# A change to a kernel

A Trainium2 kernel in raw Bass. Each change is traced through the code before it is run; then its result is given, and at the end why.

## The inputs

From the reference program:

~~~python
D_MODEL = 1024
BATCH = 1
SEQ = 256
DEPTH = 1
CHUNK = 64
N_HEADS_A = 16
HEAD_A = D_MODEL // N_HEADS_A
WIDTH_A = N_HEADS_A * HEAD_A
D_DECAY_LORA = 64
D_AAA_LORA = 64
D_GATE_LORA = 160
GN_EPS = 64e-5
SPLITS_A = (WIDTH_A, WIDTH_A, WIDTH_A, D_DECAY_LORA, D_AAA_LORA, D_GATE_LORA)
COLS_A = sum(SPLITS_A)
GMLP_CHUNK = 2 * CHUNK
N_GROUPS_B = 8
GROUP_B = 128
WIDTH_B = N_GROUPS_B * GROUP_B
LN_EPS = 1e-5
N_BRANCHES = 2
IN_COLS = COLS_A + 2 * WIDTH_B + N_BRANCHES * D_MODEL
N_EXPERTS = 32
TOP_K = 4
D_FF_EXPERT = D_MODEL
SWIGLU_LIMIT = 7.0
SWIGLU_ALPHA = 1.702
MOE_BLOCK = 128
RMS_EPS = 1e-5
kernel_name = "hybrid_rwkv7_gmlp_gated_moe_block"
_drawn_inputs = setup_inputs
def setup_inputs(seed: int = 0) -> dict:
    key = jax.random.key(seed)
    ks = jax.random.split(key, 32)
    L, D = DEPTH, D_MODEL
    f32 = jnp.float32
    def nrm(k, shape, scale):
        return jax.random.normal(k, shape, f32) * scale
    return {
        "x": jax.random.normal(ks[0], (BATCH, SEQ, D), f32),
        "norm1_g": 1.0 + nrm(ks[1], (L, D), 0.05),
        "w_in": nrm(ks[2], (L, D, IN_COLS), D ** -0.5),
        "b_gate": nrm(ks[3], (L, N_BRANCHES * D), 0.1),
        "time_mix": jax.random.uniform(ks[4], (L, COLS_A), f32),
        "w_decay_up": nrm(ks[5], (L, D_DECAY_LORA, WIDTH_A), D_DECAY_LORA ** -0.5),
        "w0": jax.random.uniform(ks[6], (L, WIDTH_A), f32, minval=-5.0, maxval=-1.0),
        "a_up": nrm(ks[7], (L, D_AAA_LORA, WIDTH_A), D_AAA_LORA ** -0.5),
        "a0": nrm(ks[8], (L, WIDTH_A), 0.1),
        "g_up": nrm(ks[9], (L, D_GATE_LORA, WIDTH_A), D_GATE_LORA ** -0.5),
        "k_k": 0.85 + nrm(ks[10], (L, WIDTH_A), 0.05),
        "k_a": 1.0 + nrm(ks[11], (L, WIDTH_A), 0.05),
        "r_k": nrm(ks[12], (L, WIDTH_A), 0.1),
        "gn_w": 1.0 + nrm(ks[13], (L, WIDTH_A), 0.05),
        "gn_b": nrm(ks[14], (L, WIDTH_A), 0.02),
        "ln_v_g": 1.0 + nrm(ks[15], (L, WIDTH_B), 0.05),
        "ln_v_b": nrm(ks[16], (L, WIDTH_B), 0.02),
        "w_spatial": nrm(ks[17], (L, N_GROUPS_B, GMLP_CHUNK, GMLP_CHUNK), GMLP_CHUNK ** -0.5),
        "b_spatial": 1.0 + nrm(ks[18], (L, N_GROUPS_B, GMLP_CHUNK), 0.1),
        "w_out": nrm(ks[19], (L, D, D), D ** -0.5),
        "norm2_g": 1.0 + nrm(ks[20], (L, D), 0.05),
        "w_router": nrm(ks[21], (L, D, N_EXPERTS), D ** -0.5),
        "b_router": nrm(ks[22], (L, N_EXPERTS), 0.01),
        "w_gate_up": nrm(ks[23], (L, N_EXPERTS, D, 2 * D_FF_EXPERT), D ** -0.5),
        "b_gate_up": nrm(ks[24], (L, N_EXPERTS, 2 * D_FF_EXPERT), 0.02),
        "w_down": nrm(ks[25], (L, N_EXPERTS, D_FF_EXPERT, D), D_FF_EXPERT ** -0.5),
        "b_down": nrm(ks[26], (L, N_EXPERTS, D), 0.02),
        "norm_f_g": 1.0 + nrm(ks[27], (D,), 0.05),
    }
def setup_inputs(seed=0):
    import zlib
    import numpy as np
    out = dict(_drawn_inputs(seed))
    spreads = {}
    factors = {'a0': 2.706, 'gn_b': 3.046, 'ln_v_b': 4.28, 'b_gate_up': 5.598, 'b_down': 6.461}
    for name, (base, spread) in spreads.items():
        noise = np.random.default_rng([zlib.crc32(name.encode()), seed]).standard_normal(out[name].shape)
        drawn = base * np.exp(spread * noise) if base else spread * noise
        out[name] = __import__('jax').numpy.asarray(drawn.astype(out[name].dtype))
    for name, factor in factors.items():
        out[name] = (out[name] * factor).astype(out[name].dtype)
    return out
~~~

## The kernel

This version passes the check below. Parts that the changes do not touch are left out, as marked.

~~~python
import numpy as np
import concourse.bass as bass
from concourse import mybir
from contextlib import ExitStack
T, D = 256, 1024
P = 128
KT = D // P
TB = T // P
HEADS, HD = 16, 64
CH = 64
NCH = T // CH
PAIRS = HEADS * NCH
# ... lines 13 to 19 left out
SLOTS = 64
# ... lines 21 to 32 left out
for _name, _n in (("vectors", HEAD), ("ident", P), ("before", P), ("ones", P), ("iota_slot", 2 * SLOTS), ("iota_exp", EXPERTS),
# ... lines 34 to 73 left out
def constants(vectors):
# ... lines 75 to 89 left out
    put("iota_slot", 1.0 + (np.arange(2 * SLOTS) % SLOTS)[None, :])
# ... lines 91 to 94 left out
def build(nc, cst, x, xt, w_in, w_decay_up, a_up, g_up, ln_v_g, ln_v_b, w_spatial, b_spatial, w_out, w_router, b_router,
# ... lines 96 to 98 left out
    V, S, G, E = nc.vector, nc.scalar, nc.gpsimd, nc.tensor
    MUL, ADD, SUB = ALU.mult, ALU.add, ALU.subtract
    ctx = ExitStack()
    with ctx:
# ... lines 103 to 121 left out
        xacc = keep.take("xacc", TB * D)
        small = keep.take("small", 512)
# ... lines 124 to 182 left out
        HALF = D // 2
# ... lines 184 to 191 left out
        oh = [m4.take(f"oh{b}", TB * 2 * SLOTS) for b in range(2)]
        biases = at("biases", FRONT + 24 * KB, D)
        bgu, bd = biases[0:2 * EXPERTS, :], biases[2 * EXPERTS:3 * EXPERTS, :]
        ysl = at("ysl", FRONT + 5888, HALF)
# ... lines 196 to 204 left out
        gc = m4.take("gc", HALF)
        acts = gc
        oht = [m4.take(f"oht{b}", T) for b in range(2)]
        nf = m4.take("nf", D)
        wr = at("wr", FRONT + 28 * KB, KT * EXPERTS)
        xT = [xacc[:, b * D:(b + 1) * D] for b in range(2)]
        m4 = Map(FRONT + 61 * KB, END)
        uc, sgm = (m4.take(n, HALF) for n in ("uc", "sgm"))
        og = [m4.take(f"og{b}", TB * P) for b in range(2)]
        aT = m4.take("aT", HALF)
        mask, posm, gate = (m4.take(n, TB * EXPERTS) for n in ("mask", "posm", "gate"))
        lg, el = (small[:, 336 + i * TB * EXPERTS:336 + (i + 1) * TB * EXPERTS] for i in range(2))
        npass = m4.take("npass", 8, i32)
# ... lines 218 to 224 left out
        ps = ctx.enter_context(nc.psum_tensor("ps", [P, 8 * 512], fp32))
        def bank(b, lo=0, n=512, parts=slice(0, P)):
            return ps[parts, 512 * b + lo:512 * b + lo + n]
# ... lines 228 to 230 left out
        names = ("act_ready aff_in at_done at_out b0_ready b_in bk_out bonus_done bv_ready cst_in csum_ready dec_ready "
                 "dvec_ready e_out eps_ready f_done f_out feat_ready fin_ready first_half ga_done ga_half ga_ready gate_made "
                 "gate_ready gb_used gc_ready gl_done gn_log gram_done gram_out gt_ps gt_ready gu_in gu_read h_ready head_in "
                 "kaff_ready kp_ready kr_ready lanes_done lanes_ld lanes_st late_in lg_done ln_mean ln_root ln_var lo_act "
                 "mT_ready mT_rest m_ready mask_ready mixed neg_max nf_in nf_ps nf_spread npass_ready nrm_done nrm_log nrm_out "
                 "o_out og_ready oh_ready oht_done oht_out ones_set out_done pieces_read plast_out pos_done pos_moved proj_done "
                 "pv_done q_ready r_done r_out rd_ready rk_done rn_ready rs_ps rs_ready s_done s_out sc_done sig_done sk_done "
                 "sp_done sp_out sq_ready ss_ready stored sumsq sumsq_rest third_stored tk_done tr_done turned_in u_done u_out "
                 "ug_ready up_done up_sig upw_in v_out var_done vc_out vn_ready w1_done w1_out wo_read wr_ready ws_in wst_ready "
                 "x1_ready x21_done x21_out x2_ps x_in x_rest_in x_root x_st xrms xt_half xt_in xt_out y_done y_out yk_done "
                 "yn_ready ys_done ysl_out ysq_out z_copied ").split()
        sm = {n: sem(n) for n in names}
# ... lines 243 to 317 left out
        def more_passes(eng, one_pass):
            with eng.register("more_passes") as count:
                def read_count():
                    eng.wait_ge(sm["npass_ready"], 1)
                    eng.reg_load(count, npass[0:1, 0:1])
                one_pass(0, read_count)
                with eng.If_ne(count, 1):
                    last = eng.value_load(npass[0:1, 0:1], min_val=1, max_val=T // SLOTS)
# ... lines 326 to 339 left out
        def _(sp):
# ... lines 341 to 344 left out
            sp.dma_start(xacc[:, 0:D], x[0, 0:P, :]).then_inc(sm["x_in"], 16)
            for i in range(2):
                sp.dma_start(xT0[:, i * half:(i + 1) * half], xt[:, i * half:(i + 1) * half]).then_inc(sm["turned_in"], 16)
            for n, (c0, w) in enumerate(A_COLS):
                if n >= 8:
                    sp.wait_ge(sm["proj_done"], n - 7)
                if n == 0:
                    for i in range(2):
                        sp.dma_start(unit(0)[:, 512 * i:512 * (i + 1)], w_in_block("a", 0)[:, 512 * i:512 * (i + 1)]).then_inc(sm["first_half"] if i == 0 else unit_sem("a", 0), 16)
                    continue
                if n == 2:
                    sp.dma_start(cs_[:, HEAD + P:], cst[:, HEAD + P:]).then_inc(sm["cst_in"], 16)
                sp.dma_start(unit(n % 8)[:, 0:KT * w], w_in_block("a", n)).then_inc(unit_sem("a", n), 16)
            for n in range(2):
                sp.wait_ge(sm["proj_done"], NA - 3 if n == 0 else NA)
                sp.dma_start(unit(4 - 4 * n, 4), w_in_block("v", n)).then_inc(unit_sem("v", n), 16)
            for j in range(len(F_LOADS)):
                if j < 4:
                    sp.wait_ge(sm["pv_done"], 2 * (j // 2) + 2)
                else:
                    sp.wait_ge(sm["f_done"], 2 * (j - 4) + 2)
                sp.dma_start(unit((2 * j + 4) % 8, 2), w_in_block("f", j)).then_inc(unit_sem("f", j), 16)
            def out_weights(*ks):
                for k in ks:
                    sp.wait_ge(sm["f_done"], 2 * (8 + k // 2) + 2)
                    sp.dma_start(unit((k + 4) % 8), w_out[0, k * P:(k + 1) * P, :]).then_inc(unit_sem("o", k), 16)
# ... lines 371 to 377 left out
            def load(n, lo, hi, full):
                sp.dma_start(ring[slot_of(n)][:, lo:hi], pieces[n][:, lo:hi]).then_inc(full, 16)
# ... lines 380 to 387 left out
            sp.wait_ge(sm["y_done"], 2)
            load_part(0, 0)
            out_weights(2, 3, 4, 5)
            sp.wait_ge(sm["y_done"], 3)
            load_part(0, 1)
            out_weights(6, 7)
            sp.wait_ge(sm["gl_done"], KT)
            load_part(2, 0)
            sp.wait_ge(sm["y_done"], NCH)
            load_part(1, 0)
            load_part(1, 1)
            load_part(3, 0)
            sp.wait_ge(sm["m_ready"], KT * NCH)
            load_part(2, 1)
            sp.wait_ge(sm["wo_read"], 1)
            load_part(4, 0)
            sp.wait_ge(sm["wo_read"], 2)
            load_part(4, 1)
            sp.wait_ge(sm["out_done"], 2 * TB)
            load_part(3, 1)
            load_part(4, 2)
            def weights(p, read_count=None):
                for n in range(RING if read_count is not None else 0, PIECES):
                    if read_count is not None and n == PIECES // 2:
                        read_count()
                    reader = (p, n - RING) if n >= RING else (p - 1, max(range(n, PIECES, RING)))
                    if n < IN_HALVES:
                        for i, (lo, hi) in enumerate(eighths(n)):
                            sp.wait_ge(sm["pieces_read"], quarters_read(*reader, hi // 2))
                            load_part(n, i)
                    else:
                        sp.wait_ge(sm["pieces_read"], quarters_read(*reader))
                        if n in TAIL_PARTS:
                            load_tail(n)
# ... lines 422 to 431 stand in the diff
            pool.wait_ge(sm["h_ready"], 1)
            pool.dma_start(upw[0:LORA, :], w_decay_up[0]).then_inc(sm["upw_in"], 16)
            pool.dma_start(upw[LORA:P, :], a_up[0]).then_inc(sm["upw_in"], 16)
            pool.wait_ge(sm["up_done"], KT)
            pool.dma_start(bsp[:, :], b_spatial[0].rearrange("g i -> (g i)").partition_broadcast(P)).then_inc(sm["aff_in"], 16)
            pool.wait_ge(sm["feat_ready"], KT)
            pool.dma_start(wsr[:, :], w_spatial).then_inc(sm["ws_in"], 16)
            pool.dma_start(lng[:, :], ln_v_g[0].partition_broadcast(P)).then_inc(sm["aff_in"], 16)
            pool.dma_start(lnb[:, :], ln_v_b[0].partition_broadcast(P)).then_inc(sm["aff_in"], 16)
            pool.wait_ge(sm["x_st"], 16)
            pool.dma_start(gu1[:, :], g_up[0, 0:P, :]).then_inc(sm["gu_in"], 16)
            for i in range(2):
                pool.dma_start(gu2[32 * i:32 * i + 32, :], g_up[0, P:GLORA, :]).then_inc(sm["gu_in"], 16)
            pool.wait_ge(sm["sp_out"], GROUPS)
            pool.wait_ge(sm["x21_out"], 2)
            pool.dma_start(wr[:, :].rearrange("p (h j n) -> p h j n", h=2, j=4),
                           w_router[0].rearrange("(h p j) n -> p h j n", h=2, j=4)).then_inc(sm["late_in"], 16)
            pool.dma_start(br[:, :], b_router[0].partition_broadcast(P)).then_inc(sm["late_in"], 16)
            pool.dma_start(bd, b_down[0]).then_inc(sm["b_in"], 16)
            for q in range(2):
                pool.dma_start(bgu[32 * q:32 * q + 32, :], b_gate_up[0, :, D * q:D * (q + 1)]).then_inc(sm["b_in"], 16)
            pool.wait_ge(sm["lg_done"], TB)
            pool.dma_start(nf[0:1, :], norm_f_g.rearrange("(o n) -> o n", o=1)).then_inc(sm["nf_in"], 16)
        @block.scalar
        def _(act):
            act_ = S.activation
            own = Own(act)
            act.dma_start(xacc[:, D:2 * D], x[0, P:T, :]).then_inc(sm["x_rest_in"], 16)
            act.dma_start(cs_[:, 0:HEAD + P], cst[:, 0:HEAD + P]).then_inc(sm["head_in"], 16)
            act.wait_ge(sm["eps_ready"], 1)
            act_(small[:, 63:64], small[:, 60:61], ACT.Sqrt).then_inc(sm["xrms"], 1)
            own("xrms")
            act.wait_ge(sm["x_in"], 16)
            act_(xj[0][:, :], xacc[:, 0:D], ACT.Square, accum_out=small[:, 0:1]).then_inc(sm["sumsq"], 1)
            own("sumsq")
            for tb in range(TB):
                if tb:
                    act.wait_ge(sm["sumsq_rest"], 1)
                act_(small[:, 2 + tb:3 + tb], small[:, tb:tb + 1], ACT.Sqrt, scale=1.0 / D, bias=small[:, 60:61]).then_inc(sm["x_root"], 1)
            def unshifted(n, dst, rows=P):
# ... lines 472 to 475 left out
                act_(dst[r, :], proj_slot(n)[r, :], ACT.Identity, scale=dvec[r, m_:m_ + 1]).then_inc(sm["z_copied"], 1)
# ... lines 477 to 490 left out
            for c in range(KT):
# ... lines 492 to 496 left out
                act_(sqb[c % 2][:, :], zk[:, c * T:(c + 1) * T], ACT.Square, scale=vcol("k_k", c)).then_inc(sm["sq_ready"], 1)
            def log_norms(c0, c1):
                act.wait_ge(sm["nrm_out"], c1)
                act_(nk[:, c0 * T:c1 * T], nk[:, c0 * T:c1 * T], ACT.Ln).then_inc(sm["nrm_log"], 1)
                own("nrm_log")
            def inverse_norm(c):
                act_(nk[:, c * T:(c + 1) * T], nk[:, c * T:(c + 1) * T], ACT.Exp, scale=-0.5).then_inc(sm["rn_ready"], 1)
            log_norms(0, KT - 2)
            inverse_norm(0)
            def turned_copies(c):
                act.wait_ge(sm["tr_done"], c + 1)
                act_(BK_v[:, c, 0, :, :], by_q(bank(6, 0, T)), ACT.Copy).then_inc(sm["bk_out"], 1)
                act.wait_ge(sm["tk_done"], c + 1)
                act_(BK_v[:, c, 1, :, :], by_q(bank(7, 0, T)), ACT.Copy).then_inc(sm["vc_out"], 1)
                act_(VC_v[:, :, c, :], by_q(bank(6, T, T)), ACT.Copy).then_inc(sm["vc_out"], 1)
            for c in range(KT):
# ... lines 513 to 517 left out
                act_(kaff[b][:, :], sa[:, c * T:(c + 1) * T], ACT.Identity, scale=vcol("k_a", c), bias=dvec[:, MIXES + c:MIXES + c + 1]).then_inc(sm["kaff_ready"], 1)
# ... lines 519 to 524 left out
                act_(dec_at(b, 1), by_q(csum[:, :]), ACT.Exp, scale=-KAPPA).then_inc(sm["dec_ready"], 1)
                act_(inv[b][:, :], csum[:, :], ACT.Exp, scale=KAPPA).then_inc(sm["dec_ready"], 1)
# ... lines 527 to 531 left out
                act_(plast[:, c * NCH:(c + 1) * NCH], dec[b][:, CH:NCH * (CH + 1):CH + 1], ACT.Copy).then_inc(sm["plast_out"], 1)
# ... lines 533 to 538 left out
            def value_gelu(m_):
                n, tb = m_ // 2, m_ % 2
                act.wait_ge(sm["pv_done"], m_ + 1)
                act_(vsb[:, tb * D + 512 * n:tb * D + 512 * n + 512], bank(m_), ACT.Gelu, accum_out=small[:, 320 + 2 * n + tb:321 + 2 * n + tb]).then_inc(sm["v_out"], 1)
# ... lines 543 to 568 left out
            for tb in range(TB):
                act.wait_ge(sm["ln_mean"], 2)
                act_(squares[:, :], vsb[:, tb * D:(tb + 1) * D], ACT.Square, bias=small[:, 324 + tb:325 + tb], accum_out=small[:, 326 + tb:327 + tb]).then_inc(sm["ln_var"], 1)
                own("ln_var")
# ... lines 573 to 584 left out
            act_(small[:, 328:330], small[:, 326:328], ACT.Sqrt, scale=1.0 / D, bias=small[:, 61:62]).then_inc(sm["ln_root"], 1)
# ... lines 586 to 588 left out
            act_(xw[32:64, :], ps[32:64, 4 * 512:6 * 512], ACT.Copy).then_inc(sm["w1_out"], 1)
            gate_sigmoid(tile_no("b", 4))
            act.wait_ge(sm["x21_done"], 1)
            act_(GBs[0:32, :, 32:64], ps[0:32, 6 * 512:8 * 512].rearrange("p (s n) -> p s n", s=SYS), ACT.Copy).then_inc(sm["x21_out"], 1)
            gate_sigmoid(tile_no("b", 5))
            def inverse_deviation(q):
# ... lines 595 to 597 left out
                act_(rd[:, :], bank(3), ACT.Ln, scale=1.0 / HD, bias=small[:, 62:63]).then_inc(sm["gn_log"], 1)
                own("gn_log")
                act_(rd[:, :], rd[:, :], ACT.Exp, scale=-0.5).then_inc(sm["rd_ready"], 1)
            for q in range(NCH):
                act.wait_ge(sm["r_done"], q + 1)
                act_(rb[:, :], bank(4), ACT.Copy).then_inc(sm["r_out"], 1)
# ... lines 604 to 611 left out
                if q == NCH - 1:
                    act_(small[:, 63:64], small[:, 62:63], ACT.Ln)
                act.wait_ge(sm["y_done"], q + 1)
                act_(ysq[:, :], bank(7), ACT.Square).then_inc(sm["ysq_out"], 1)
                if q < NCH - 1:
                    act_(yn[q][:, :], bank(7), ACT.Copy).then_inc(sm["y_out"], 1)
# ... lines 618 to 620 left out
            def x2_square(tb, half):
                act.wait_ge(sm["o_out"], 2 * tb + half + 1)
                act_(aT[:, :], x2p[:, tb * D + HALF * half:tb * D + HALF * (half + 1)], ACT.Square,
                     accum_out=small[:, 20 + 2 * tb + half:21 + 2 * tb + half]).then_inc(sm["sumsq"], 1)
                own("sumsq")
            def x2_root(tb):
                act.wait_ge(sm["ss_ready"], tb + 1)
                act_(small[:, 28 + tb:29 + tb], small[:, 21 + 2 * tb:22 + 2 * tb], ACT.Sqrt, scale=1.0 / D, bias=small[:, 26 + tb:27 + tb]).then_inc(sm["xrms"], 1)
                own("xrms")
            def exponent(tb):
                act.wait_ge(sm["neg_max"], tb + 1)
                e_ = slice(tb * EXPERTS, (tb + 1) * EXPERTS)
                act_(el[:, e_], lg[:, e_], ACT.Exp, bias=small[:, 30 + tb:31 + tb]).then_inc(sm["e_out"], 1)
                own("e_out")
            mT_v = mT[:, :].rearrange("p (k t) -> p k t", k=KT)
# ... lines 636 to 639 left out
            act_(mT_v[:, :, 0:P], ps[:, 4 * 512:6 * 512].rearrange("p (k t) -> p k t", k=KT), ACT.Copy).then_inc(sm["mT_ready"], 1)
            own("mT_ready")
            act.wait_ge(sm["x2_ps"], 3)
            act_(mT_v[:, 0:4, P:T], bank(4).rearrange("p (k t) -> p k t", k=4), ACT.Copy).then_inc(sm["mT_ready"], 1)
            own("mT_ready")
# ... lines 645 to 649 left out
            def last_slots_out(p):
                act.wait_ge(sm["pieces_read"], quarters_read(p, PIECES - 1))
                b, slots = dn_place(LAST)
                act_(slots[:, :], bank(b), ACT.Copy).then_inc(sm["ysl_out"], 1)
            def slots_out(p, e):
                act.wait_ge(sm["pieces_read"], quarters_read(p, dn_piece(e)))
                act_(ysl[:, :], bank(DN_BANK), ACT.Copy).then_inc(sm["ysl_out"], 1)
            def moe(p, read_count=None):
                if read_count is None:
                    last_slots_out(p - 1)
                for e in range(EXPERTS + 1):
                    if 2 <= e < EXPERTS:
                        slots_out(p, e - 2)
                    if e >= 1:
                        act.wait_ge(sm["oht_done"], after(p, e))
                        act_(oht[(e - 1) % 2][:, :], bank(MISC_BANK, 0, T), ACT.Copy).then_inc(sm["oht_out"], 1)
                        act.wait_ge(sm["at_done"], after(p, e))
                        b, turned = at_place(e - 1)
                        act_(turned[:, :], bank(b), ACT.Copy).then_inc(sm["at_out"], 1)
                    if e == EXPERTS:
                        slots_out(p, e - 2)
                    if e == WHOLE and read_count is not None:
                        act.wait_ge(sm["gt_ps"], TB)
                        act_(gt[64:96, :], bank(MISC_BANK, 0, T, slice(64, 96)), ACT.Copy).then_inc(sm["gt_ready"], 1)
                    if e in SPREAD and read_count is not None:
                        half = SPREAD.index(e)
                        act.wait_ge(sm["nf_ps"], half + 1)
                        act_(nf[:, HALF * half:HALF * (half + 1)], bank(MISC_BANK), ACT.Copy).then_inc(sm["nf_spread"], 1)
                    if e < EXPERTS:
                        act.wait_ge(sm["gc_ready"], after(p, e + 1))
                        act_(sgm[:, :], gc[:, :], ACT.Sigmoid, scale=ALPHA).then_inc(sm["sig_done"], 1)
                    if e == EXPERTS and read_count is not None:
                        read_count()
            more_passes(act, moe)
            act_(small[:, 63:64], small[:, 60:61], ACT.Sqrt).then_inc(sm["xrms"], 1)
            own("xrms")
            done = act.value_load(npass[0:1, 0:1], min_val=1, max_val=T // SLOTS)
            last_slots_out(done - 1)
            for tb in range(TB):
                act.wait_ge(sm["sc_done"], done * TB + tb)
                act_(x2p[:, 0:D], ps[:, 2 * tb * 512:(2 * tb + 2) * 512], ACT.Square, accum_out=small[:, 20 + tb:21 + tb]).then_inc(sm["sumsq"], 1)
# ... lines 691 to 698 stand in the diff
            link, own = Chain(dve, dve_chain), Own(dve)
            link(V.memset(small[:, 60:61], RMS_EPS))
            link(V.memset(small[:, 61:62], LN_EPS))
            V.memset(small[:, 62:63], GN_EPS).then_inc(sm["eps_ready"], 1)
            own("eps_ready")
            for b in range(2):
                V.memset(dec[b][:, 0:NCH * (CH + 1):CH + 1], 1.0).then_inc(sm["ones_set"], 1)
            dve.wait_ge(sm["x_rest_in"], 16)
            V.scalar_tensor_tensor(xj[1][:, :], xacc[:, D:2 * D], 1.0, xacc[:, D:2 * D], MUL, MUL, accum_out=small[:, 1:2]).then_inc(sm["sumsq_rest"], 1)
            for tb in range(TB):
                dve.wait_ge(sm["x_root"], tb + 1)
                V.reciprocal(small[:, 4 + tb:5 + tb], small[:, 2 + tb:3 + tb]).then_inc(sm["rs_ready"], 1)
            dve.wait_ge(sm["head_in"], 16)
            dve.wait_ge(sm["turned_in"], 32)
            dve.wait_ge(sm["rs_ps"], TB)
            for k in range(KT):
                c_ = slice(k * T, (k + 1) * T)
                V.scalar_tensor_tensor(hT[:, c_], xT0[:, c_], vcol("norm1", k), bank(4, 0, T), MUL, MUL).then_inc(sm["h_ready"], 1)
            first = VEC["mix_r"][0]
            V.tensor_scalar(dvec[:, 0:MIXES], vec[:, first:first + MIXES], -1.0, 1.0, MUL, ADD).then_inc(sm["dvec_ready"], 1)
            first = VEC["k_a"][0]
            V.tensor_scalar(dvec[:, MIXES:MIXES + KT], vec[:, first:first + KT], -1.0, 1.0, MUL, ADD).then_inc(sm["dvec_ready"], 1)
            def mix(n, dst, col, rows=P):
                dve.wait_ge(sm["z_copied"], n + 1)
                r = slice(0, rows)
                V.scalar_tensor_tensor(dst[r, 1:T], proj_slot(n)[r, 0:T - 1], col[r, :], dst[r, 1:T], MUL, ADD).then_inc(sm["mixed"], 1)
            for i in range(3):
                mix(i, zl[i], vcol("mix_lora", i), 64 if i == 2 else P)
            def square_norm(c):
                dve.wait_ge(sm["nrm_done"], c + 1)
                V.tensor_scalar(nk[:, c * T:(c + 1) * T], bank(6, 0, T), 1e-24, None, ALU.max).then_inc(sm["nrm_out"], 1)
            for c in range(KT):
                mix(KEYS + c, zk[:, c * T:(c + 1) * T], vcol("mix_k", c))
                if c:
# ... lines 733 to 782 left out
            link(V.memset(xl[:, :], 0.0))
            link(V.memset(xl[:, 0:1024:33], 1.0))
# ... lines 785 to 787 left out
            for s in range(31):
                n, m_ = s + 1, 31 - s
                pr = prod[:, 0:n * m_].rearrange("p (n t) -> p n t", n=n)
                link(V.tensor_tensor(pr, xl_v[:, 0:n, s].unsqueeze(2).to_broadcast([P, n, m_]),
# ... lines 792 to 795 left out
                else:
                    link(last)
                if s == 12:
                    dve.wait_ge(sm["v_out"], 4)
                    link(V.tensor_tensor(small[:, 324:326], small[:, 320:322], small[:, 322:324], ADD))
                    V.tensor_scalar(small[:, 324:326], small[:, 324:326], -1.0 / D, None, MUL).then_inc(sm["ln_mean"], 2)
            def normed_values(tb):
                v_ = vsb[:, tb * D:(tb + 1) * D]
                link(V.tensor_scalar(v_, v_, small[:, 324 + tb:325 + tb], small[:, 330 + tb:331 + tb], ADD, MUL))
                link(V.tensor_tensor(v_, v_, lng[:, :], MUL))
                V.tensor_tensor(v_, v_, lnb[:, :], ADD).then_inc(sm["vn_ready"], 1)
            def spatial_gate(g):
                dve.wait_ge(sm["sp_done"], g + 1)
                link(V.tensor_tensor(t1[:, 256 * (g % 2):256 * (g % 2) + T].rearrange("p (b i) -> p b i", b=TB),
# ... lines 810 to 819 left out
            def gate_a(c):
                dve.wait_ge(sm["f_out"], tile_no("a", c) + 1)
                dve.wait_ge(sm["gl_done"], c + 1)
                link(V.tensor_tensor(GA_v[:, c, :], bank(2 + c % 2, 0, T), sga[c % 2][:, :], MUL))
                link(V.scalar_tensor_tensor(XM_v[:, c, :], XM_v[:, c, :], vcol("gn_b", c), GA_v[:, c, :], ADD, MUL))
# ... lines 825 to 833 left out
            link(V.reciprocal(small[:, 330:332], small[:, 328:330]))
# ... lines 835 to 853 left out
            def state(q):
# ... lines 855 to 860 left out
                else:
                    link(V.tensor_tensor(new[:, :], bank(6), old[:, :], ADD))
# ... lines 863 to 869 left out
            def merged(q, cs):
                dve.wait_ge(sm["yn_ready"], q + 1)
                y_, x_, g_ = by_c(yn[q][:, :])[:, cs, :], XM_v[:, cs, token_cols(q)], GA_v[:, cs, token_cols(q)]
                link(V.tensor_tensor(y_, y_, g_, MUL))
# ... lines 874 to 900 left out
            link(V.tensor_tensor(by_c(t1[:, :]), by_c(bank(7)), GA_v[:, :, token_cols(last)], MUL))
            merged(2, slice(0, KT))
            dve.wait_ge(sm["rd_ready"], NCH)
            link(V.tensor_tensor(t1[:, :], rd[:, :], t1[:, :], MUL))
            V.tensor_tensor(XM_v[:, :, token_cols(last)], XM_v[:, :, token_cols(last)], by_c(t1[:, :]), ADD).then_inc(sm["m_ready"], KT)
            def x2(tb, half):
                dve.wait_ge(sm["out_done"], 2 * tb + half + 1)
                c_ = slice(tb * D + HALF * half, tb * D + HALF * (half + 1))
                V.tensor_tensor(x2p[:, c_], xacc[:, c_], bank(2 * tb + half), ADD).then_inc(sm["o_out"], 1)
                own("o_out")
            def half_mean(tb):
                dve.wait_ge(sm["sumsq"], 2 * tb + 2)
                V.tensor_scalar(small[:, 26 + tb:27 + tb], small[:, 20 + 2 * tb:21 + 2 * tb], 1.0 / D, RMS_EPS, MUL, ADD).then_inc(sm["ss_ready"], 1)
            def inverse_rms(tb):
                dve.wait_ge(sm["xrms"], 2 + tb)
                link(V.reciprocal(small[:, 24 + tb:25 + tb], small[:, 28 + tb:29 + tb]))
            def top4(tb):
# ... lines 918 to 920 left out
                link(V.scalar_tensor_tensor(lg[:, e_], bank(6 + tb, 0, EXPERTS), small[:, 24 + tb:25 + tb], br[:, :], MUL, ADD))
                link(V.max(m8, lg[:, e_]))
                link(V.max_index(i8, m8, lg[:, e_]))
                link(V.tensor_copy(f8, i8))
                pk = picked[:, :].rearrange("p (e k) -> p e k", k=TOPK)
                link(V.tensor_tensor(pk, C("iota_exp").unsqueeze(2).to_broadcast([P, EXPERTS, TOPK]),
                                     f8[:, 0:TOPK].unsqueeze(1).to_broadcast([P, EXPERTS, TOPK]), ALU.is_equal))
                V.tensor_reduce(mask[:, e_], pk, AX.X, ADD).then_inc(sm["mask_ready"], 1)
                V.tensor_scalar(small[:, 30 + tb:31 + tb], m8[:, 0:1], -1.0, None, MUL).then_inc(sm["neg_max"], 1)
                own("mask_ready")
            def positions(tb):
                e_ = slice(tb * EXPERTS, (tb + 1) * EXPERTS)
                dve.wait_ge(sm["pos_done"], tb + 1)
                link(V.scalar_tensor_tensor(posm[:, e_], bank(6, 64 + tb * EXPERTS, EXPERTS), 1.0, mask[:, e_], ADD, MUL))
            def gates(tb):
                e_ = slice(tb * EXPERTS, (tb + 1) * EXPERTS)
                dve.wait_ge(sm["e_out"], tb + 1)
                link(V.tensor_tensor(el[:, e_], el[:, e_], mask[:, e_], MUL))
                link(V.tensor_reduce(small[:, 32 + tb:33 + tb], el[:, e_], AX.X, ADD))
                link(V.reciprocal(small[:, 34 + tb:35 + tb], small[:, 32 + tb:33 + tb]))
                V.tensor_scalar(gate[:, e_], el[:, e_], small[:, 34 + tb:35 + tb], None, MUL).then_inc(sm["gate_ready"], 1)
            def slots_of(pair, tb):
                for i in range(2):
                    e = 2 * pair + i
                    col = tb * EXPERTS + e
                    c0 = tb * 2 * SLOTS + i * SLOTS
                    last = V.tensor_scalar(oh[pair % 2][:, c0:c0 + SLOTS], C("iota_slot")[:, 0:SLOTS], posm[:, col:col + 1], small[:, 24 + tb:25 + tb],
                                           ALU.is_equal, MUL)
                last.then_inc(sm["oh_ready"], 1)
            def passes():
                link(V.reduce_max(small[:, 40:41], bank(MISC_BANK, 0, EXPERTS), AX.X))
                link(V.tensor_scalar(small[:, 41:42], small[:, 40:41], SLOTS + 0.5, 1.0, ALU.is_gt, ADD))
                for k in range(2, T // SLOTS):
                    link(V.scalar_tensor_tensor(small[:, 41:42], small[:, 40:41], k * SLOTS + 0.5, small[:, 41:42], ALU.is_gt, ADD))
                V.tensor_copy(npass[:, 0:1], small[:, 41:42]).then_inc(sm["npass_ready"], 1)
            mT_v = mT[:, :].rearrange("p (k t) -> p k t", k=KT)
            by_k = lambda a: a.rearrange("p (k t) -> p k t", t=2 * SLOTS)
            x2(0, 0)
            x2(0, 1)
            half_mean(0)
            inverse_rms(0)
            dve.wait_ge(sm["late_in"], 32)
            V.tensor_tensor(wr[:, :].rearrange("p (k n) -> p k n", k=KT), wr[:, :].rearrange("p (k n) -> p k n", k=KT),
                            vec[:, VROWS:VROWS + KT].unsqueeze(2).to_broadcast([P, KT, EXPERTS]), MUL).then_inc(sm["wr_ready"], 1)
            top4(0)
# ... lines 966 to 972 stand in the diff
            inverse_rms(1)
            top4(1)
            positions(1)
            slots_of(0, 1)
            def gathered(p, pair, half, b):
                dve.wait_ge(sm["ga_done"], p * EXPERTS + 2 * pair + half + 1)
                r = VROWS + 4 * half
                V.tensor_tensor(by_k(xT[pair % 2])[:, 4 * half:4 * half + 4, :], by_k(bank(b)),
                                vec[:, r:r + 4].unsqueeze(2).to_broadcast([P, 4, 2 * SLOTS]), MUL).then_inc(sm["xt_out"], 1)
            def first_gathered(k):
                if k % 4:
                    dve.wait_ge(sm["ga_done"], k // 4 + 1)
                else:
                    dve.wait_ge(sm["ga_half"], k // 4 + 1)
                r = VROWS + k
                V.tensor_tensor(by_k(xT[0])[:, k:k + 2, :], bank(FIRST_BANKS[k // 2], 0, T).rearrange("p (k t) -> p k t", k=2),
                                vec[:, r:r + 2].unsqueeze(2).to_broadcast([P, 2, 2 * SLOTS]), MUL).then_inc(sm["xt_out" if k % 4 else "xt_half"], 1)
            def weighted_slots(e):
                for tb in range(TB):
                    i = tb * EXPERTS + e
                    last = V.tensor_scalar(og[e % 2][:, tb * P:(tb + 1) * P], C("iota_slot"), posm[:, i:i + 1], gate[:, i:i + 1],
                                           ALU.is_equal, MUL)
                last.then_inc(sm["og_ready"], 1)
            def moe(p, read_count=None):
                if read_count is None:
                    dve.wait_ge(sm["ga_done"], after(p, 0))
                    dve.wait_ge(sm["oht_done"], after(p, 0))
                    V.tensor_scalar(posm[:, :], posm[:, :], float(-SLOTS), None, ADD).then_inc(sm["pos_moved"], 1)
                    dve.wait_ge(sm["pos_moved"], p)
                    slots_of(0, 0)
                    slots_of(0, 1)
                if read_count is None:
                    gathered(p, 0, 0, MISC_BANK)
                    gathered(p, 0, 1, DN_BANK)
                else:
                    for k in range(0, KT, 2):
                        first_gathered(k)
                    gates(0)
                    gates(1)
                    dve.wait_ge(sm["gate_ready"], 2)
                for e in range(EXPERTS):
                    pair = e // 2 + 1
                    if e >= 2:
                        dve.wait_ge(sm["oht_done"], after(p, e - 1))
                    weighted_slots(e)
                    if pair < EXPERTS // 2:
                        if e % 2 == 0:
                            if pair >= 2:
                                dve.wait_ge(sm["ga_done"], p * EXPERTS + 2 * pair - 2)
                            for tb in range(TB):
                                slots_of(pair, tb)
                        else:
                            gathered(p, pair, 0, MISC_BANK)
                            gathered(p, pair, 1, MISC_BANK)
                    if e == 2 and read_count is not None:
                        dve.wait_ge(sm["pos_done"], 3)
                        passes()
                    dve.wait_ge(sm["pieces_read"], quarters_read(p, gu_piece(e, 1)))
                    pairs = ps[:, GU_BANK * 512:(GU_BANK + 2) * 512].rearrange("p (f two) -> p two f", two=2)
                    V.tensor_scalar(gc[:, :], pairs[:, 0, :], LIMIT, None, ALU.min).then_inc(sm["gc_ready"], 1)
                    V.tensor_scalar(uc[:, :], pairs[:, 1, :], LIMIT, -LIMIT, ALU.min, ALU.max).then_inc(sm["gu_read"], 1)
                    dve.wait_ge(sm["gu_read"], after(p, e + 1))
                    V.scalar_tensor_tensor(uc[:, :], uc[:, :], 1.0, gc[:, :], ADD, MUL).then_inc(sm["ug_ready"], 1)
                    dve.wait_ge(sm["ug_ready"], after(p, e + 1))
                    dve.wait_ge(sm["sig_done"], after(p, e + 1))
                    by_row = lambda t: t[:, :].rearrange("q (p r) -> q p r", r=4)
                    V.tensor_tensor(acts[:, :].rearrange("q (r p) -> q p r", r=4), by_row(uc), by_row(sgm), MUL).then_inc(sm["act_ready"], 1)
                if read_count is not None:
# ... lines 1041 to 1050 stand in the diff
        def _(pe):
            mm, tr = E.matmul, E.transpose
            ident = C("ident")
            hv = hT[:, :].rearrange("p (k t) -> p k t", k=KT)
            pe.wait_ge(sm["head_in"], 16)
            for tb in range(TB):
                pe.wait_ge(sm["rs_ready"], tb + 1)
                mm(bank(4, tb * P, P), small[:, 4 + tb:5 + tb].to_broadcast([P, P]), ident, start=True, stop=True).then_inc(sm["rs_ps"], 1)
            def project(n):
                w = A_COLS[n][1]
                if n:
                    pe.wait_ge(unit_sem("a", n), unit_filled("a", n))
                else:
                    pe.wait_ge(sm["first_half"], 16)
                earlier = [m_ for m_ in range(n) if proj_bank(m_) == proj_bank(n)]
                if earlier:
                    pe.wait_ge(sm["mixed"], earlier[-1] + 1)
                elif n == RV + 2:
                    pe.wait_ge(sm["up_sig"], 2 * KT)
                for k in range(KT):
                    if n == 0:
                        pe.wait_ge(sm["h_ready"], k + 1)
                        if k == KT // 2:
                            pe.wait_ge(unit_sem("a", n), unit_filled("a", n))
                    last = mm(proj_slot(n)[0:w, :], unit(n % 8)[:, k * w:(k + 1) * w], hv[:, k, :], start=k == 0, stop=k == KT - 1)
                last.then_inc(sm["proj_done"], 1)
            def lora_up(c):
                if c == 0:
                    pe.wait_ge(sm["lo_act"], 1)
                    pe.wait_ge(sm["upw_in"], 32)
                if c >= 2:
                    pe.wait_ge(sm["up_sig"], 2 * (c - 1))
                for b_, rows in ((2, slice(0, LORA)), (3, slice(LORA, P))):
                    last = mm(bank(b_ + 2 * (c % 2), 0, T), upw[rows, c * P:(c + 1) * P], zl[0][rows, :], start=True, stop=True)
# ... lines 1085 to 1332 left out
                    at_once(rows_of_state(q), state_of_values(q))
                else:
                    at_once(rows_of_state(q))
                fill(q, 0)
                if q == last_chunk:
                    project_out(0, 0, range(0, 4))
                    variances(q - 1)
                if q == 0:
                    at_once(solved(q), rows_of_values(q + 1))
                else:
                    at_once(solved(q), outputs_of_state(q))
                    if q < last_chunk:
                        at_once(outputs_of_values(q), rows_of_values(q + 1))
                    else:
                        at_once(outputs_of_values(q))
                fill(q, 1)
                if q < last_chunk:
                    at_once(state_of_solved(q), outputs_of_solved(q))
                else:
                    at_once(outputs_of_solved(q))
                fill(q, 2)
            project_out(0, 0, range(4, KT))
            variances(last_chunk)
            project_out(0, 1, range(KT))
            mv = mT[:, :].rearrange("p (k t) -> p k t", k=KT)
            def turn_x2(tb, half):
                pe.wait_ge(sm["o_out"], 2 * tb + half + 1)
                if tb:
                    pe.wait_ge(sm["mT_ready"], 1)
                for k in range(4 * half, 4 * half + 4):
                    last = tr(ps[:, 4 * 512 + k * P:4 * 512 + (k + 1) * P], x2p[:, tb * D + k * P:tb * D + (k + 1) * P], ident)
                last.then_inc(sm["x2_ps"], 1)
            def logits(tb, ks):
                pe.wait_ge(sm["mT_ready"], tb + 1)
# ... lines 1367 to 1374 stand in the diff
            def residual(tb):
                pe.wait_ge(sm["o_out"], 2 * tb + 2)
                for half in range(2):
                    mm(bank(OUT_BANK + 2 * tb + half), ident, x2p[:, tb * D + HALF * half:tb * D + HALF * (half + 1)].rearrange("q (j p) -> q p j", j=4), start=False, stop=False, skip_group_check=True)
            project_out(1, 0, range(0, 4))
            turn_x2(0, 0)
            turn_x2(0, 1)
            project_out(1, 1, range(0, 4))
            project_out(1, 0, range(4, 6))
            project_out(1, 1, range(4, 6))
            logits(0, range(KT))
            project_out(1, 0, range(6, KT))
            project_out(1, 1, range(6, 7))
            turn_x2(1, 0)
            project_out(1, 1, range(7, KT))
            def gate_rows():
                pe.wait_ge(sm["gate_ready"], 2)
                for tb in range(TB):
                    mm(bank(MISC_BANK, tb * P, P, slice(64, 96)), gate[:, tb * EXPERTS:(tb + 1) * EXPERTS], ident, start=True, stop=True).then_inc(sm["gt_ps"], 1)
            def down_bias():
                pe.wait_ge(sm["gt_ready"], 1)
                for tb in range(TB):
                    for half in range(2):
                        mm(bank(OUT_BANK + 2 * tb + half), gt[64:96, tb * P:(tb + 1) * P], bd[:, HALF * half:HALF * (half + 1)], start=False, stop=False, skip_group_check=True)
            m0, m1_ = mask[:, 0:EXPERTS], mask[:, EXPERTS:2 * EXPERTS]
            logits(1, range(0, 4))
            turn_x2(1, 1)
            pe.wait_ge(sm["mask_ready"], 1)
            mm(bank(6, 64, EXPERTS), C("before"), m0, start=True, stop=True)
            mm(bank(6, 96, EXPERTS), C("ones"), m0, start=True, stop=False, skip_group_check=True).then_inc(sm["pos_done"], 1)
            logits(1, range(4, KT))
            def last_positions():
                pe.wait_ge(sm["mask_ready"], 2)
                mm(bank(6, 96, EXPERTS), C("before"), m1_, start=False, stop=True, skip_group_check=True).then_inc(sm["pos_done"], 1)
            def gather(pair, k, b, tbs):
                for tb in tbs:
                    last = mm(bank(b, (k % 4) * 2 * SLOTS, 2 * SLOTS), x2p[:, tb * D + k * P:tb * D + (k + 1) * P], oh[pair % 2][:, tb * 2 * SLOTS:(tb + 1) * 2 * SLOTS],
# ... lines 1412 to 1414 left out
            def first_gather(k, tb):
                last = mm(bank(FIRST_BANKS[k // 2], k % 2 * 2 * SLOTS, 2 * SLOTS), x2p[:, tb * D + k * P:tb * D + (k + 1) * P], oh[0][:, tb * 2 * SLOTS:(tb + 1) * 2 * SLOTS],
# ... lines 1417 to 1419 left out
            def gate_up(p, e, k):
# ... lines 1421 to 1425 left out
                x_ = xT[e // 2 % 2][:, (2 * k + e % 2) * SLOTS:(2 * k + e % 2 + 1) * SLOTS]
# ... lines 1427 to 1432 left out
            def bias(e):
                for half in range(2):
                    for q in range(2):
                        r = slice(32 * q, 32 * q + 32)
                        mm(bank(GU_BANK + q, 0, 512, slice(64 * half, 64 * half + 64)), ident[r, 32 * q + e:32 * q + e + 1].to_broadcast([32, SLOTS]),
                           bgu[r, :].rearrange("p (m h c) -> p m h c", h=2, c=8)[:, :, half, :], start=False, stop=False, skip_group_check=True)
            def down(p, e, quarters=range(4)):
# ... lines 1440 to 1443 left out
                for quarter in quarters:
# ... lines 1445 to 1449 left out
                    for r in (2 * quarter, 2 * quarter + 1):
                        c0 = r % 4 * P + r // 4 * SLOTS
                        for half in range(2):
                            last = mm(bank(b, 0, 512, slice(64 * half, 64 * half + 64)), turned[:, c0:c0 + SLOTS],
# ... lines 1454 to 1470 left out
            def scatter(p, e, tbs=range(TB)):
# ... lines 1472 to 1474 left out
                for tb in tbs:
# ... lines 1476 to 1478 left out
                    if e == LAST:
                        last.then_inc(sm["sc_done"], 1)
            pe.sem_inc(sm["sc_done"], 1)
            def moe(p, read_count=None):
                first_pass = read_count is not None
                xt_of = lambda pair, half: p * EXPERTS + 2 * pair + half + 1
# ... lines 1485 to 1501 left out
                for e in range(EXPERTS):
                    pair = e // 2 + 1
                    if first_pass and e == 1:
                        pe.wait_ge(sm["oh_ready"], xt_of(pair, 1))
                        for k_ in range(4):
                            gather(pair, k_, MISC_BANK, range(TB))
                    if e or not first_pass:
                        pe.wait_ge(sm["gu_read"], after(p, e))
                    for k in range(KT):
# ... lines 1511 to 1518 left out
                        gathering = e % 2 and pair < EXPERTS // 2
                        if gathering and k == 0 and not (first_pass and e == 1):
                            pe.wait_ge(sm["oh_ready"], xt_of(pair, 1))
                            if e > 1:
                                pe.wait_ge(sm["oht_out"], after(p, e - 1))
                            for k_ in range(4):
                                gather(pair, k_, MISC_BANK, range(TB))
                        if k == (1 if e == LAST else 2):
# ... lines 1527 to 1529 left out
                            if e:
                                if e % 2 == 0:
                                    pe.wait_ge(sm["xt_out"], xt_of(e // 2, 1))
                                elif gathering:
                                    pe.wait_ge(sm["xt_out"], xt_of(pair, 0))
# ... lines 1535 to 1538 left out
                        if gathering and k == 5:
                            pe.wait_ge(sm["oht_out"], after(p, e))
                            for k_ in range(4, KT):
                                gather(pair, k_, MISC_BANK, range(TB))
# ... lines 1543 to 1555 left out
                        if first_pass and e in SPREAD and k == 4:
# ... lines 1557 to 1559 left out
                            mm(bank(MISC_BANK), C("ones", slice(0, 1)), nf[0:1, HALF * half:HALF * (half + 1)], start=True, stop=True).then_inc(sm["nf_ps"], 1)
# ... lines 1561 to 1597 left out
~~~

## The check

Each version is built for the chip and then run in the instruction-level simulator with its race detector on. The run must end, and the outputs must be finite and agree with the reference within bounds. A version can fail by a data race, a semaphore race, a deadlock, NaN or inf, wrong values, a read of memory that it has not written, or a refusal by the build. The simulator fills memory that was never written with NaN and refuses most reads of bytes that still belong to an earlier tile.

## Change 1, to the kernel above

~~~diff
--- before.py
+++ after.py
@@ -422,10 +422,10 @@
                         else:
                             load(n, 0, PIECE, ring_full[slot_of(n)])
             more_passes(sp, weights)
-            sp.wait_ge(sm["fin_ready"], 2)
+            sp.wait_ge(sm["fin_ready"], 4)
             sp.dma_start(out[0, 0:P, :], xacc[:, 0:D]).then_inc(sm["stored"], 16)
-            sp.wait_ge(sm["fin_ready"], 4)
-            sp.dma_start(out[0, P:T, HALF:D], xacc[:, D + HALF:2 * D]).then_inc(sm["stored"], 16)
+            sp.wait_ge(sm["fin_ready"], 6)
+            sp.dma_start(out[0, P:T, 0:HALF], xacc[:, D:D + HALF]).then_inc(sm["stored"], 16)
             sp.wait_ge(sm["stored"], 32)
         @block.gpsimd
         def _(pool):
@@ -691,8 +691,10 @@
                 own("sumsq")
                 act_(small[:, 22 + tb:23 + tb], small[:, 20 + tb:21 + tb], ACT.Sqrt, scale=1.0 / D, bias=small[:, 60:61]).then_inc(sm["xrms"], 1)
                 own("xrms")
-            act.wait_ge(sm["fin_ready"], 3)
-            act.dma_start(out[0, P:T, 0:HALF], xacc[:, D:D + HALF]).then_inc(sm["third_stored"], 16)
+            act.wait_ge(sm["fin_ready"], 5)
+            act_(xacc[:, D + HALF:2 * D], xacc[:, D + HALF:2 * D], ACT.Copy, scale=small[:, 25:26]).then_inc(sm["xrms"], 1)
+            own("xrms")
+            act.dma_start(out[0, P:T, HALF:D], xacc[:, D + HALF:2 * D]).then_inc(sm["third_stored"], 16)
             act.wait_ge(sm["third_stored"], 16)
         @block.vector
         def _(dve):
@@ -966,7 +968,8 @@
             x2(1, 0)
             x2(1, 1)
             dve.wait_ge(sm["x2_ps"], 4)
-            V.tensor_copy(mT_v[:, 4:8, P:T], bank(5).rearrange("p (k t) -> p k t", k=4)).then_inc(sm["mT_rest"], 1)
+            for pair in range(2):
+                V.tensor_copy(mT_v[:, 4 + 2 * pair:6 + 2 * pair, P:T], bank(5, 2 * P * pair, 2 * P).rearrange("p (k t) -> p k t", k=2)).then_inc(sm["mT_rest"], 1)
             half_mean(1)
             positions(0)
             slots_of(0, 0)
@@ -1041,10 +1044,14 @@
                     read_count()
             more_passes(dve, moe)
             dve.wait_ge(sm["nf_spread"], 2)
+            done = dve.value_load(npass[0:1, 0:1], min_val=1, max_val=T // SLOTS)
+            dve.wait_ge(sm["sc_done"], done * TB + 1)
+            V.tensor_tensor(xacc[:, D + HALF:2 * D], bank(3), nf[:, HALF:D], MUL).then_inc(sm["fin_ready"], 1)
             for tb in range(TB):
                 dve.wait_ge(sm["xrms"], 5 + tb)
-                link(V.reciprocal(small[:, 24 + tb:25 + tb], small[:, 22 + tb:23 + tb]))
-                for half in range(2):
+                V.reciprocal(small[:, 24 + tb:25 + tb], small[:, 22 + tb:23 + tb]).then_inc(sm["fin_ready"], 1)
+                dve.wait_ge(sm["fin_ready"], 2 + 3 * tb)
+                for half in range(2 - tb):
                     c_ = slice(tb * D + HALF * half, tb * D + HALF * (half + 1))
                     V.scalar_tensor_tensor(xacc[:, c_], bank(2 * tb + half), small[:, 24 + tb:25 + tb], nf[:, HALF * half:HALF * (half + 1)], MUL, MUL).then_inc(sm["fin_ready"], 1)
         @block.tensor
@@ -1367,8 +1374,8 @@
                 pe.wait_ge(sm["wr_ready"], 1)
                 o = bank(6 + tb, 0, EXPERTS)
                 for k in ks:
-                    if tb and k == 4:
-                        pe.wait_ge(sm["mT_rest"], 1)
+                    if tb and k in (4, 6):
+                        pe.wait_ge(sm["mT_rest"], k // 2 - 1)
                     last = mm(o, mv[:, k, tb * P:(tb + 1) * P], wr[:, k * EXPERTS:(k + 1) * EXPERTS], start=k == 0, stop=k == KT - 1)
                 if KT - 1 in ks:
                     last.then_inc(sm["lg_done"], 1)
~~~

### Trace

1. The diff, hunk by hunk.
- SP tail: waits on `fin_ready` become 4 and 6. The second store moves to `out[0, P:T, 0:HALF]` from `xacc[:, D:D + HALF]`.
- ACT tail: the wait becomes `fin_ready` 5. A Copy in place on `xacc[:, D + HALF:2 * D]`, scaled by `small[:, 25:26]`, increments `xrms`. The store moves to columns HALF:D.
- DVE middle: the copy of bank 5 into `mT_v[:, 4:8, P:T]` becomes two copies, each with +1 on `mT_rest`.
- DVE tail: adds `value_load` of `npass`, a wait on `sc_done`, and a product of bank 3 and `nf[:, HALF:D]` into xacc. The reciprocals now increment `fin_ready`, and the inner loop is `range(2 - tb)`.
- PE `logits`: `mT_rest` waits at k = 4 and k = 6.

2. `fin_ready` by hand. The product gives 1. At tb=0 the reciprocal gives 2, the wait is 2 + 0 = 2, and the halves give 3 and 4. At tb=1 the reciprocal gives 5, the wait is 2 + 3 = 5, and `range(1)` gives 6. SP at 4 has both halves of rows 0:P. SP at 6 has `xacc[:, D:D + HALF]`. ACT at 5 has the product and the reciprocal in column 24 + 1 = 25. All increments come from DVE, whose queue is strict FIFO, and each `fin_ready` wait on DVE covers everything issued before it.

3. `xrms` by hand. The printed increments are 1 at the start, 2 and 3 from `x2_root`, 4 from the Sqrt after `more_passes`, then 5 and 6 in the tb loop, and 7 from the new Copy. DVE waits for 5 and 6. Could the seventh meet the wait for 6? It follows `fin_ready` 5, which DVE raises only after passing that wait. The cycle does not exist either: ACT raises 5 and 6 before it waits for `fin_ready` 5.

4. The new Copy. It is an SBUF to SBUF ACTIVATE with a [P, 1] scale, an operand form ScalarE takes. In place, element by element, the addresses coincide. `own("xrms")` sits between the Copy and the DMA; the body of `Own` is left out, but the same call guards every use of an ACT result by ACT in the tb loop. The stored region is disjoint from SP's `xacc[:, D:D + HALF]`. The value is bank 3 times nf times the inverse rms, the same product as before in another order.

5. `mT_rest`. Pair 0 copies bank 5 columns 0:256 to k = 4, 5, and pair 1 copies 256:512 to k = 6, 7. Each side is [P, 2, 128]. In `logits(1, range(4, KT))` the waits are 4 // 2 - 1 = 1 and 6 // 2 - 1 = 2. Each matches the copy holding the k it guards. Both copies follow `x2_ps` 4, so both halves of bank 5 are written. ACT's copy at that point reads bank 4, another bank.

6. `value_load` on DVE. The register is read from `npass[0:1, 0:1]`, written by DVE with `npass_ready`, and `read_count` in `more_passes` waits for `npass_ready` 1 on this engine first. ACT makes the same load on its own queue.

7. `sc_done`. PE adds 1 before `moe`, then each last-expert scatter adds 1 per tb. After `done` passes the count is 1 + 2·done. With done = 1: 2 after tb=0 and 3 after tb=1. With done = 4: 8 and 9. DVE waits for done·2 + 1, so bank 3 holds the finished sum.

8. Are the bytes that the new product writes free? `xT[1]` is `xacc[:, D:2 * D]`, read by PE in `gate_up`. Matmuls complete in program order and the last scatter follows those reads, so the wait in step 7 covers them. `nf[:, HALF:D]` was spread by ACT, and `dve.wait_ge(sm["nf_spread"], 2)` stands before it.

9. Who else touches bank 3 then? ACT at tb=1 waits for `act.wait_ge(sm["sc_done"], done * TB + tb)`, which is done·2 + 1, the same value as DVE's new wait. It then runs `act_(x2p[:, 0:D], ps[:, 2 * tb * 512:(2 * tb + 2) * 512], ACT.Square, ...)`. With tb = 1 that is columns 1024:2048, banks 2 and 3, all 128 partitions. DVE reads `bank(3)`, columns 1536:2048, all 128 partitions. Is there an edge between them? DVE's product precedes its wait on `xrms` 5, so it follows no ACT result of the tb loop. ACT's Square waits on `sc_done` and its own earlier work, and its first `fin_ready` wait comes after the loop. Neither access is ordered after the other.

10. What the earlier text had here. DVE read bank(2) and bank(3) only after `dve.wait_ge(sm["xrms"], 6)`, which ACT raises after its tb=1 Square. At tb=0 DVE read banks 0 and 1 while ACT could be reading 2 and 3: no shared bank. The change moves the bank 3 read out from behind `xrms` 6, and nothing added replaces that edge.

11. Is a pair of reads harmless? The Trainium skill's page on PSUM says no: ScalarE and VectorE on one bank and quadrant at once raise `PSUM_COLLISION`, reads against reads included, and colliding reads mostly return wrong data. Its rule is to guard by bank and quadrant. All four quadrants are shared here. The overlap is likely in time as well: if ACT has finished its tb=0 part, both engines are released by the same increment. ACT streams 1024 elements with bank 3 in the second half, at least 427 ns later at 1.2 GHz, while DVE streams 512 elements from PSUM at 0.96 GHz, about 533 ns. If ACT is still in tb=0 the exact overlap shifts, but no dependency excludes it.

12. The remaining reads of DVE's tail: `bank(2 * tb + half)` at tb=0 is banks 0 and 1 after `xrms` 5, while ACT may be on 2 and 3. At tb=1 it is bank 2 after `xrms` 6, when both Squares are finished. Those stay apart. The new ACT Copy reads SBUF only.

13. Weighing. Counts, stores, the `mT_rest` split and the xacc reuse all close. The one open place is bank 3, read by DVE and by ACT with no order between them. As byte accesses they are two reads and harm nothing, so the outcome turns on whether the check applies the bank rule to two readers. The chip's rule does, and an unordered pair is present for every number of passes. The forecast is a PSUM bank conflict reported as a race, with a pass as the main alternative.

Verdict before the run: it fails with a data race (chance of passing: 36 in 100).

### Result

The version failed with a data race.

~~~text
PsumBankConflict: PSUM bank conflict (core 0): Activation READ(ps) and the earlier DVE READ(ps) both use PSUM bank 3, partitions 0-31, and nothing orders them: the earlier instruction is DVE instruction #639 and engine Activation is only synchronized with DVE instructions through #638.
Prior Instruction I-4720 : DVE TensorTensor wait:S[sc_done]>=R[DVE_tmp_4717] out=[dt.float32@xacc_51_set+1536:[[2048, 128], [1, 512]]] in=[dt.float32@ps_set+1536:[[4096, 128], [1, 512]], dt.float32@nf_141_set+512:[[1024, 128], [1, 512]]] op=AluOpType.mult  update:S[fin_ready]++1
Current Instruction I-2691 : ACT Activation wait:S[sc_done]>=R[Activation_tmp_2688] out=[dt.float32@x2p_136_set:[[2048, 128], [1, 1024]], dt.float32@small_52_set+21:[[512, 128], [1, 1]]] in=[dt.float32@ps_set+1024:[[4096, 128], [1, 1024]], 0, 1, 0] func=ActivationFunctionType.Square  update:S[sumsq]++1
~~~

## Trying a fix

Step 9 found it: I-4720 is DVE's product on bank 3, I-2691 ACT's tb=1 Square on banks 2 and 3. DVE #639 is past ACT's known #638. ACT should wait for `fin_ready` 1; holding DVE for `xrms` 6 would undo the early product.

~~~diff
--- before.py
+++ after.py
@@ -688,4 +688,6 @@
             for tb in range(TB):
                 act.wait_ge(sm["sc_done"], done * TB + tb)
+                if tb:
+                    act.wait_ge(sm["fin_ready"], 1)
                 act_(x2p[:, 0:D], ps[:, 2 * tb * 512:(2 * tb + 2) * 512], ACT.Square, accum_out=small[:, 20 + tb:21 + tb]).then_inc(sm["sumsq"], 1)
                 own("sumsq")
~~~

The product's increment is the first of `fin_ready`, so ACT's tb=1 Square follows DVE's read of bank 3. No cycle arises: the product needs only `nf_spread` 2 and `sc_done`, and ACT raises `xrms` 5 before the new wait. Later `fin_ready` increments come from DVE in order after the counted one. Banks 0, 1 and 2 stay apart. The remaining risk is the tail that the first run never reached, chiefly the in-place Copy and its store. Chance of passing: 88 in 100.

The patched version passed the check.

The pass confirms that the new edge clears the conflict and that the rest of the tail, the in-place Copy included, holds in the simulator; the patched version was not run on a chip. The patch cures the fault. It keeps the early product and gives up only the overlap of that product with ACT's tb=1 Square. The product also follows DVE's `more_passes` and `value_load`, which the forecast's "needs only" omits; neither waits for that Square.

## Why change 1 failed

The deciding rule is on the Trainium skill's page on PSUM: ScalarE and VectorE may not access one bank and quadrant at once, two reads included. On a chip an overlap raises `PSUM_COLLISION`, and the readers mostly get wrong data. Before the change, `dve.wait_ge(sm["xrms"], 5 + tb)` at tb=1 kept DVE's read of the bank behind ACT's Square.

The trace in hindsight. The forecast was right. Step 9 decided it, and step 10 named the lost `xrms` 6 edge correctly. The result settles the doubt left in step 13: the check applies the bank rule to two readers. Step 4 rested on the left-out body of `Own`; the patched version keeps that Copy and store and passed. The timing overlap in step 11 is an estimate, not run, and the message does not depend on it. No second fault showed.

To carry over. When a PSUM read is moved ahead of a wait on another engine, list that engine's reads of the same bank and quadrant as well as its writes, and look for an edge between each pair. Two engines released by the same semaphore value are not ordered with each other by that alone.
